# A change to a kernel

A Trainium2 kernel in raw Bass. Each change is traced through the code before it is run; then its result is given, and at the end why.

## The inputs

From the reference program:

~~~python
D_MODEL = 1024
BATCH = 1
SEQ = 512
DEPTH = 2
HEAD_DIM = 64
FOX_HEADS = (3 * D_MODEL) // (8 * HEAD_DIM)
FOX_WIDTH = FOX_HEADS * HEAD_DIM
DIFF_QK_DIM = 32
DIFF_V_DIM = 2 * DIFF_QK_DIM
DIFF_HEADS = D_MODEL // (4 * DIFF_V_DIM)
DIFF_WIDTH = DIFF_HEADS * DIFF_V_DIM
SGU_HEAD_DIM = 64
SGU_WIDTH = D_MODEL - FOX_WIDTH - DIFF_WIDTH
SGU_HEADS = SGU_WIDTH // SGU_HEAD_DIM
CHUNK = 128
Q_BLOCK = 128
IN_COLS = 3 * FOX_WIDTH + FOX_HEADS + 3 * DIFF_WIDTH + 2 * SGU_WIDTH
D_FF = 2816
ALPHA = (2 * DEPTH) ** 0.25
BETA = (8 * DEPTH) ** -0.25
LN_EPS = 1e-5
NEG_INF = -1e30
kernel_name = 'hybrid_fox_diff_sgu_macaron_deepnorm'
_drawn_inputs = setup_inputs
def setup_inputs(seed: int = 0) -> dict:
    key = jax.random.key(seed)
    ks = jax.random.split(key, 32)
    L, D, F = DEPTH, D_MODEL, D_FF
    def nrm(k, shape, scale):
        return jax.random.normal(k, shape, jnp.float32) * scale
    def gain(k, shape):
        return 1.0 + nrm(k, shape, 0.02)
    return {
        'x': nrm(ks[0], (BATCH, SEQ, D), 1.0),
        'ffn_a_w_gate': nrm(ks[1], (L, D, F), D ** -0.5),
        'ffn_a_w_up': nrm(ks[2], (L, D, F), D ** -0.5),
        'ffn_a_w_down': nrm(ks[3], (L, F, D), BETA * F ** -0.5),
        'norm_a_g': gain(ks[4], (L, D)),
        'norm_a_b': nrm(ks[5], (L, D), 0.02),
        'w_in': nrm(ks[6], (L, D, IN_COLS), D ** -0.5),
        'fox_f_bias': jax.random.uniform(ks[7], (L, FOX_HEADS), jnp.float32, 1.0, 4.0),
        'diff_lambda_q1': nrm(ks[8], (L, DIFF_QK_DIM), 0.1),
        'diff_lambda_k1': nrm(ks[9], (L, DIFF_QK_DIM), 0.1),
        'diff_lambda_q2': nrm(ks[10], (L, DIFF_QK_DIM), 0.1),
        'diff_lambda_k2': nrm(ks[11], (L, DIFF_QK_DIM), 0.1),
        'diff_norm_g': gain(ks[12], (L, DIFF_WIDTH)),
        'sgu_norm_g': gain(ks[13], (L, SGU_WIDTH)),
        'sgu_norm_b': nrm(ks[14], (L, SGU_WIDTH), 0.02),
        'sgu_w_s': nrm(ks[15], (L, SGU_HEADS, CHUNK, CHUNK), CHUNK ** -0.5),
        'sgu_b_s': 1.0 + nrm(ks[16], (L, SGU_HEADS, CHUNK), 0.1),
        'w_out': nrm(ks[17], (L, D, D), BETA * D ** -0.5),
        'norm_m_g': gain(ks[18], (L, D)),
        'norm_m_b': nrm(ks[19], (L, D), 0.02),
        'ffn_b_w_gate': nrm(ks[20], (L, D, F), D ** -0.5),
        'ffn_b_w_up': nrm(ks[21], (L, D, F), D ** -0.5),
        'ffn_b_w_down': nrm(ks[22], (L, F, D), BETA * F ** -0.5),
        'norm_b_g': gain(ks[23], (L, D)),
        'norm_b_b': nrm(ks[24], (L, D), 0.02),
    }
def setup_inputs(seed=0):
    import zlib
    import numpy as np
    out = dict(_drawn_inputs(seed))
    spreads = {}
    factors = {'diff_lambda_q1': 2.923,
     'diff_lambda_k1': 7.174,
     'diff_lambda_q2': 3.924,
     'diff_lambda_k2': 3.282,
     'diff_norm_g': 22.378,
     'sgu_norm_g': 32.903,
     'sgu_norm_b': 33.629,
     'sgu_b_s': 2.892}
    for name, (base, spread) in spreads.items():
        noise = np.random.default_rng([zlib.crc32(name.encode()), seed]).standard_normal(out[name].shape)
        drawn = base * np.exp(spread * noise) if base else spread * noise
        out[name] = __import__('jax').numpy.asarray(drawn.astype(out[name].dtype))
    for name, factor in factors.items():
        out[name] = (out[name] * factor).astype(out[name].dtype)
    return out
~~~

## The kernel

This version passes the check below. Parts that the changes do not touch are left out, as marked.

~~~python
from contextlib import ExitStack
import math
import numpy as np
import concourse.bass as bass
from concourse import mybir
ALU = mybir.AluOpType
ACT = mybir.ActivationFunctionType
F32 = mybir.dt.float32
F32R = mybir.dt.float32r
AX = mybir.AxisListType
P = 128
L = 2
D = 1024
S = 512
F = 2816
NT = S // P
NC = D // P
NPAIR = F // P // 2
HD = 64
FOX_H, DIFF_H, SGU_H = 6, 4, 6
FOX_W, DIFF_W, SGU_W = FOX_H * HD, DIFF_H * HD, SGU_H * HD
MIX = DIFF_W + 2 * SGU_W + FOX_H
FOX_P, DIFF_P = FOX_H // 2, DIFF_H // 2
ALPHA = (2 * L) ** 0.25
EPS = 1e-5
NEG = -1e30
SLOPES = [2.0 ** (-8.0 * (h + 1) / DIFF_H) for h in range(DIFF_H)]
LAM_INIT = [0.8 - 0.6 * math.exp(-0.3 * l) for l in range(L)]
C_FQ, C_FK, C_FV, C_FF = 0, FOX_W, 2 * FOX_W, 3 * FOX_W
C_DQ = C_FF + FOX_H
C_DK, C_DV, C_Z = C_DQ + DIFF_W, C_DQ + 2 * DIFF_W, C_DQ + 3 * DIFF_W
NAT_COLS = [[(C_Z + SGU_W, SGU_W), (C_FF, FOX_H), (C_FV, 122)],
            [(C_Z, SGU_W), (C_FV + 122, 128)],
            [(C_FV + 250, 134), (C_DV, DIFF_W)]]
NPROJ = len(NAT_COLS)
NAT_N = [sum(n for _, n in cols) for cols in NAT_COLS]
F_AT = SGU_W
V_PARTS = [(SGU_W + FOX_H, 0, 122), (SGU_W, 122, 128), (0, 250, 390)]
KHALF = NC // 2
NAT_HALF = 256
SLOT = 2 * D
BODIES = FOX_P + DIFF_P
A_FFN, A_NAT, A_QK, A_WO, A_FFN2, A_ALL = (int(x) for x in np.cumsum([0, NPAIR, NPROJ, BODIES, 1, NPAIR]))
B_FFN, B_NAT, B_WO, B_FFN2, B_ALL = (int(x) for x in np.cumsum([0, NPAIR, NPROJ, 2, NPAIR]))
D_FFN, D_WO, D_FFN2, D_ALL = (int(x) for x in np.cumsum([0, NPAIR, 1, NPAIR]))
AU_FFN2, AU_ALL = A_WO, A_ALL - 1
BU_FFN2, BU_ALL = B_WO, B_ALL - 2
PLAIN = 1
SEVENS = NPAIR - PLAIN
Y_WO, Y_FFN2, Y_ALL = PLAIN, PLAIN + 1, 2 * PLAIN + 1
STEPS = 2 * NT
FILL = 3
A_NATS = [A_NAT, A_NAT + 2, A_NAT + 3]
# ... lines 54 to 63 stand in the diff
LATE = [(3, "D", 0), (1, "D", D), (4, "B", 0), (2, "B", D)]
EARLY_BODY = 3
WHOLE = 6
TURNS = {(0, 1): (0, 7), (0, 5): (2, 6), (2, 1): (3, 7), (2, 5): (1, 6)}
TURN_AT = list(TURNS)
FIRST_ITEMS = [(0, 0), (0, 1), (0, 2), (1, 0), (1, 1), (1, 2), (0, 3), (1, 3)]
# ... lines 70 to 76 stand in the diff
OUT_DVE, OUT_ACT = (0, 1, 2), (3,)
SEVEN = [("A11", "B11"), ("S3", "T3"), ("S1", "T1"), ("S2", "T2"), ("A12", "B21"), ("A22", "T4"), ("S4", "B22")]
A_AT = {k: i for i, k in enumerate(("A11", "S3", "S1", "S2", "A12", "A22", "S4"))}
S_AT = {k: i for i, k in enumerate(("S3", "S4", "S1", "S2"))}
B_AT = {k: i for i, k in enumerate(("T1", "B11", "B21", "B22"))}
T_AT = {k: i for i, k in enumerate(("T2", "T3", "T4"))}
AHEAD = 1
IDLE_TURNS = (14, 16)
HELD = 1
BEGUN = 6
HALF_BANKS = [(2, 3, 4, 5), (6, 7, 4, 5)]
SEED_BANKS = (4, 5, 6, 7)
SEED_TILES = (0, 1, 3)
FFN_BANK = [4, 5, 6, 7, 0, 1, 2, 3]
Y_ADDS = (8 - 2 * len(SEED_TILES), 8, 8 - 2 * len(SEED_TILES))
def build(nc, x_in, a_w, b_w, d_w, gb_row, gb_col, mix_row, mix_col, ws_in, lamv, out):
    ctx = ExitStack()
    with ctx:
        def sb(name, shape, dt=F32):
            return ctx.enter_context(nc.sbuf_tensor(name, shape, dt))
        def sem(name):
            return ctx.enter_context(nc.semaphore(name))
        stacks = nc.dram_tensor("stacks", [BODIES, 2, STACK, 4, S], F32, kind="Internal").ap()
        psum = ctx.enter_context(nc.psum_tensor("psum", [P, 8, 512], F32))
        bank = [psum[:, i, :] for i in range(8)]
        raw = {s: sb(f"raw{s}", [P, SLOT]) for s in "ABD"}
        whi = {s: sb(f"whi{s}", [P, SLOT], F32R) for s in "ABD"}
        wlo = {s: sb(f"wlo{s}", [P, SLOT], F32R) for s in "ABD"}
        xhi = sb("xhi", [P, NC, S], F32R)
        xlo = sb("xlo", [P, NC, S], F32R)
        res = sb("res", [P, NT, D])
        nat = sb("nat", [P, NT, D])
        s32 = sb("s32", [P, 4, 512])
        hl = sb("hl", [P, 10, 512], F32R)
        vals = sb("vals", [P, NT, FOX_W + DIFF_W])
        thi = sb("thi", [P, 3 * 512], F32R)
        gbr = sb("gbr", [P, 2, D])
        gbc = sb("gbc", [P, 2, NC])
        mix = sb("mix", [P, MIX + NT * 2 * HD])
        mixc = sb("mixc", [P, SGU_H])
        ident = sb("ident", [P, P])
        identr = sb("identr", [P, P], F32R)
        maskr = sb("maskr", [P, P], F32R)
        since = sb("since", [P, 7 * P])
        alpha = sb("alpha", [P, 1])
        idle = sb("idle", [P, 10])
        free = sb("free", [P, 8])
        ahead = sb("ahead", [P, 16])
        eps = sb("eps", [P, 1])
        qscale = sb("qscale", [P, BODIES])
        half = sb("half", [P, 4 * DIFF_H])
        brow = sb("brow", [P, S], F32R)
        st = sb("st", [P, NT, 2, 6])
        mv = sb("mv", [P, NT, 2])
        ve = sb("ve", [P, NT])
        rstd = sb("rstd", [P, NT])
        nmr0 = sb("nmr0", [P, NT])
        mone = sb("mone", [P, 1])
        nmr = sb("nmr", [P, NT])
        gst = sb("gst", [P, NT, 6])
        gmv = sb("gmv", [P, NT, 2])
        gve = sb("gve", [P, NT])
        grs = sb("grs", [P, NT])
        flog = sb("flog", [P, NT, FOX_H])
        fneg = sb("fneg", [P, NT, FOX_H])
        fexp = sb("fexp", [P, NT, FOX_H])
        fln = sb("fln", [P, NT, FOX_H])
        lf = sb("lf", [P, NT, FOX_H])
        negm = sb("negm", [P, 4])
        rsum = sb("rsum", [P, 4])
        rinv = sb("rinv", [P, STEPS, 2])
        wlam = sb("wlam", [P, STEPS])
        lamp = sb("lamp", [P, L, 2, 2, 32])
        lams = sb("lams", [P, L, 2])
        lame = sb("lame", [P, L, 2])
        nlam = sb("nlam", [P, L])
        olam = sb("olam", [P, L])
        ilam = sb("ilam", [P, L])
        nlam1 = sb("nlam1", [P, 1])
        dms = sb("dms", [P, NT * DIFF_H])
# ... lines 157 to 318 left out
        def is_diff(G):
            return G // STEPS in DIFF_AT
# ... lines 321 to 327 left out
        def count(l, G, m):
            if m == 0:
                return l * ALL + G + 1
            return l * DIFF_P * STEPS + sum(is_diff(g) for g in range(G + 1))
        block = ctx.enter_context(nc.Block())
        @block.sync
        def _(sp):
            w_in_dram = {"A": a_w, "B": b_w, "D": d_w}
            def fill(s, n):
                if s == "A" and isinstance(n, int) and n == 0:
                    for h, half_landed in enumerate((a0_landed, landed["A"])):
                        sp.dma_start(a0_half(raw["A"][:, :], h), a0_half(a_w[0, :, :], h)).then_inc(half_landed, 16)
                    return
                if isinstance(n, int) and n == 0:
                    sp.dma_start(raw[s][:, :], w_in_dram[s][0, :, :]).then_inc(landed[s], 16)
                    return
                sp.wait_ge(lo_ok[s], n + AHEAD)
                sp.dma_start(raw[s][:, :], w_in_dram[s][bass.ds(n, 1), :, :].rearrange("a p n -> (a p) n")).then_inc(landed[s], 16)
            def norm_columns(q):
                sp.dma_start(gbc[:, :, :], gb_col[bass.ds(q, 1), :, :, :].rearrange("a p g c -> (a p) g c")).then_inc(gbc_landed, 16)
            def norm_rows(q):
                sp.dma_start(gbr[:, :, :], gb_row[bass.ds(q, 1), :, :].broadcast_to([P, 2, D])).then_inc(gbr_landed, 16)
            def norm_params(q):
                norm_columns(q)
                if q < 3 * L:
                    norm_rows(q)
            def ffn(l, f):
                a0 = l * A_ALL + (A_FFN2 if f else A_FFN)
                b0 = l * B_ALL + (B_FFN2 if f else B_FFN)
                with sp.Fori(0, NPAIR - 1) as i:
                    fill("A", a0 + i + 1)
                    fill("B", b0 + i + 1)
                    fill("D", l * D_ALL + f * D_FFN2 + i + 1)
                fill("A", a0 + NPAIR)
                q = 3 * l + 2 * f
                sp.wait_ge(res_ok, (q + 1) * NT)
                sp.wait_ge(x32_ok, (q + 1) * 2 * NC)
                norm_params(q + 1)
            sp.dma_start(nat[:, 0:1, :], x_in[:, 0:1, :]).then_inc(x0_landed, 16)
            sp.dma_start(nat[:, 1:2, :], x_in[:, 1:2, :]).then_inc(x_landed, 16)
            fill("A", 0)
            sp.dma_start(res[:, 2:4, :], x_in[:, 2:4, :]).then_inc(x2_landed, 16)
            for l in range(L):
                fill("B", l * B_ALL)
                fill("D", l * D_ALL)
                if l == 0:
                    sp.dma_start(lamp[:, :, :, :, :], lamv.broadcast_to([P, L, 2, 2, 32])).then_inc(lam_landed, 16)
                    sp.wait_ge(pos_ok, 1 + DIFF_H)
                    for b in range(BODIES):
                        for h in range(2):
                            sp.dma_start(stacks[b, h, STACK - 1:STACK, 0:2, :],
                                         vals[0:1, 0:2, 0:S]).then_inc(rows_put, 16)
                            if b in DIFF_AT:
                                i = 2 * DIFF_AT.index(b) + h
                                for m in range(2):
                                    sp.dma_start(stacks[b, h, STACK - 1:STACK, 2 + m, :],
                                                 brow[32 * i:32 * i + 1, :].bitcast(F32)).then_inc(rows_put, 16)
                ffn(l, 0)
                fill("B", l * B_ALL + B_NAT)
                fill("D", l * D_ALL + D_WO)
                sp.wait_ge(tlo_ok, (2 * l + 1) * SEVENS)
                sp.dma_start(mixr, mix_row[bass.ds(l, 1), :].broadcast_to([P, MIX])).then_inc(mix_landed, 16)
                sp.dma_start(mixc[:, :], mix_col[bass.ds(l, 1), :, :].rearrange("a p n -> (a p) n")).then_inc(mix_landed, 16)
                fill("A", l * A_ALL + A_NAT + 1)
                fill("B", l * B_ALL + B_NAT + 1)
                sp.wait_ge(x_ok, (3 * l + 2) * 2 * NC)
                sp.dma_start(wsr, ws_in[bass.ds(l, 1), :, :].rearrange("a p n -> (a p) n")).then_inc(ws_landed, 16)
                def put(b, tile, order, put_ok):
                    for s in range(4):
                        for j, part in enumerate(order):
                            sp.dma_start(stacks[b, s // 2, j * ROWS:(j + 1) * ROWS, tile + s % 2, :],
                                         part[s * ROWS:(s + 1) * ROWS, :].bitcast(F32)).then_inc(put_ok, 16)
                def put_query(b):
                    hi, lo = stage(b)[0:2]
                    sp.wait_ge(qk_ok, (l * BODIES + b) * 2 + 1)
                    put(b, 0, (hi, hi, lo), q_put)
                def put_key(b):
                    hi, lo = stage(b)[2:4]
                    sp.wait_ge(qk_ok, (l * BODIES + b) * 2 + 2)
                    put(b, 2, (hi, lo, hi), k_put)
                fill("A", l * A_ALL + A_NATS[1])
                fill("B", l * B_ALL + B_NAT + 2)
                put_query(0)
                put_key(0)
                fill("A", l * A_ALL + A_NATS[2])
# ... lines 413 to 419 stand in the diff
                sp.wait_ge(res_ok, (3 * l + 2) * NT)
                sp.wait_ge(x32_ok, (3 * l + 2) * 2 * NC)
                norm_params(3 * l + 2)
                fill("A", l * A_ALL + A_QK + 2)
                for b in range(1, BODIES):
                    put_query(b)
                    put_key(b)
                    fill("A", l * A_ALL + A_QK + b + 2)
                    if b == 2:
                        fill("B", l * B_ALL + B_WO + 1)
                fill("D", l * D_ALL + D_FFN2)
                fill("B", l * B_ALL + B_FFN2)
                ffn(l, 1)
            for c in (0, NC // 2):
                sp.wait_ge(out_act, c + NC // 2)
                sp.dma_start(out[:, c:c + NC // 2, 0:HALF], out_half[0][:, c:c + NC // 2, :]).then_inc(out_done, 16)
            for i in range(NT):
                c = slice(2 * i, 2 * i + 2)
                if i in OUT_DVE:
                    sp.wait_ge(out_dve, 2 * OUT_DVE.index(i) + 2)
                else:
                    sp.wait_ge(out_act, NC + 2 * OUT_ACT.index(i) + 2)
                sp.dma_start(out[:, c, HALF:S], out_half[1][:, c, :]).then_inc(out_done, 16)
            sp.wait_ge(out_done, 16 * (2 + NT))
        @block.gpsimd
        def _(pool):
            g = nc.gpsimd
            n = 0
            def done(ins):
                nonlocal n
                n += 1
                ins.then_inc(const_ok, 1)
            g.memset(ident[:, :], 0.0).then_inc(ident_ok, 1)
            pool.wait_ge(ident_ok, 1)
            g.affine_select(out=ident[:, :], in_=ident[:, :], compare_op=ALU.not_equal, fill=1.0, base=0,
                            pattern=[[-1, P]], channel_multiplier=1).then_inc(ident_ok, 1)
            done(g.memset(vals[0:1, 0:2, 0:S], -1.0))
            pool.wait_ge(const_ok, n)
            g.iota(pos, pattern=[[1, S]], base=0, channel_multiplier=0,
                   allow_small_or_imprecise_dtypes=True).then_inc(pos_ok, 1)
            pool.wait_ge(pos_ok, 1)
            done(g.memset(mask, 0.0))
            done(g.memset(since[:, :], 1.0))
            done(g.memset(half[:, :], -0.5))
            done(g.memset(alpha[:, :], ALPHA))
            done(g.memset(eps[:, :], EPS))
            done(g.memset(mone[:, :], -1.0))
            g.memset(rstd[:, :], 1.0).then_inc(rstd_ok, NT)
            g.memset(nmr[:, :], 0.0).then_inc(nmr_ok, NT)
            for l in range(L):
                done(g.memset(olam[:, l:l + 1], 1.0 - LAM_INIT[l]))
                done(g.memset(ilam[:, l:l + 1], LAM_INIT[l]))
            for p in range(BODIES):
                done(g.memset(qscale[:, p:p + 1], (HD // 2) ** -0.5 if p in DIFF_AT else HD ** -0.5))
            pool.wait_ge(const_ok, n)
            done(g.affine_select(out=mask, in_=mask, compare_op=ALU.is_ge, fill=NEG, base=0,
                                 pattern=[[-1, P]], channel_multiplier=1))
            done(g.affine_select(out=since[:, :], in_=since[:, :], compare_op=ALU.is_ge, fill=0.0, base=-3 * P,
                                 pattern=[[1, 7 * P]], channel_multiplier=-1))
            pool.wait_ge(const_ok, n)
            assert n == CONSTS
            def wait_here():
                g.tensor_tensor(idle[:, 1:2], eps[:, :], eps[:, :], ALU.add)
            def scale_gain(q):
                pool.wait_ge(gbr_landed, 16 * q)
                for w in range(2):
                    g.tensor_tensor(gbr[:, w, :], gbr[:, w, :], alpha[:, :].broadcast_to([P, D]), ALU.mult).then_inc(rs_step, 1)
            def residual(l):
                q = 3 * l + 1
                s0 = q * 7
                pool.wait_ge(rs_step, s0 + 2)
                pool.wait_ge(za_ok, 3 * q + 3)
                pool.wait_ge(zd_ok, q + 1)
                pool.wait_ge(x_ok, (q + 1) * 2 * NC)
                def gain(t):
                    g.tensor_tensor(res[:, t, :], nat[:, t, :], gbr[:, 0, :], ALU.mult).then_inc(rs_step, 1)
                def bias(t, k):
                    pool.wait_ge(rs_step, s0 + 2 + k)
                    g.tensor_tensor(res[:, t, :], res[:, t, :], gbr[:, 1, :], ALU.add).then_inc(res_ok, 1)
                def rest():
                    for t in range(NT):
                        bias(t, t + 1)
                    g.memset(idle[:, 2:3], 0.0).then_inc(rs_step, 1)
                for t in range(NT):
                    gain(t)
                return rest
            def root(v, out_, in_, step, k, ready, n_):
                g.tensor_tensor(v, in_, eps[:, :].broadcast_to([P, n_]), ALU.add).then_inc(step, 1)
                pool.wait_ge(step, k)
                g.tensor_tensor(out_, v, half[:, 0:n_], ALU.pow).then_inc(ready, 1)
            def norm(l, j):
                q = 3 * l + j
                for t in range(NT):
                    pool.wait_ge(mv_ok, NT * q + t + 1)
                    g.tensor_tensor(ve[:, t:t + 1], mv[:, t, 1:2], eps[:, :], ALU.add).then_inc(ve_ok, 1)
                    g.tensor_tensor(nmr0[:, t:t + 1], mv[:, t, 0:1], mone[:, :], ALU.mult).then_inc(nmr_step, 1)
                    pool.wait_ge(ve_ok, NT * q + t + 1)
                    g.tensor_tensor(rstd[:, t:t + 1], ve[:, t:t + 1], half[:, 0:1], ALU.pow).then_inc(rstd_ok, 1)
                    pool.wait_ge(nmr_step, NT * q + t + 1)
                    pool.wait_ge(rstd_ok, NT * q + t + 5)
                    g.tensor_tensor(nmr[:, t:t + 1], nmr0[:, t:t + 1], rstd[:, t:t + 1], ALU.mult).then_inc(nmr_ok, 1)
            wait_here()
            for l in range(L):
                scale_gain(3 * l + 1)
                norm(l, 0)
                residual_rest = residual(l)
                pool.wait_ge(ws_landed, 16 * l + 16)
                wait_here()
                g.affine_select(out=wsr, in_=wsr, compare_op=ALU.is_ge, fill=0.0, base=0,
                                pattern=[[0, SGU_H], [1, P]], channel_multiplier=-1).then_inc(ws_tri, 1)
                pool.wait_ge(gmv_ok, NT * l + NT)
                root(gve[:, :], grs[:, :], gmv[:, :, 1], gve_ok, l + 1, grs_ok, NT)
                residual_rest()
                def half_lo(s, h, ready, n, lo_done):
                    pool.wait_ge(ready, n)
                    c = slice(h * D, h * D + D)
                    g.tensor_tensor(wlo[s][:, c], raw[s][:, c], whi[s][:, c].bitcast(F32), ALU.subtract).then_inc(lo_done, 1)
                def query_half(b):
                    half_lo("A", 0, qw_hi_ok, l * BODIES + b, qw_ok)
                def key_half(b):
                    half_lo("A", 1, hi_ok["A"], l * A_ALL + A_QK + b + 1, lo_ok["A"])
                def load_stack(b, h):
                    n = l * BODIES + b + 1
                    pool.wait_ge(q_put, 16 * 12 * n)
                    pool.wait_ge(k_put, 16 * 12 * n)
                    if b:
                        G = (b - 1) * STEPS + (h + 1) * NT - 1
                        pool.wait_ge(s_done[1 if is_diff(G) else 0], count(l, G, 1 if is_diff(G) else 0))
                    else:
                        pool.wait_ge(y_done, (l * Y_ALL + Y_WO) * 8 + AHEAD)
                    for lo, hi in ((STACK - 1, STACK), (0, STACK - 1)):
                        g.dma_start(stack[h][lo:hi, :, :], stacks[b, h, lo:hi, :, :]).then_inc(stacked[h], 16)
                def norm_root(p):
                    c = slice(p * STEPS, p * STEPS + STEPS)
                    pool.wait_ge(dms_ok, l * DIFF_P + p + 1)
                    root(dve_[:, c], drs[:, c], dms[:, c], dve_ok, l * DIFF_P + p + 1, drs_ok, STEPS)
                pool.wait_ge(rows_put, 16 * 18)
                pool.wait_ge(c_put, 16 * 2 * FOX_H * (l + 1))
                load_stack(0, 0)
                load_stack(0, 1)
                query_half(1)
                key_half(1)
                query_half(2)
                key_half(2)
                for h, lo_done in enumerate((None, lo_ok["B"])):
                    pool.wait_ge(hi_ok["B"], l * B_ALL + B_WO + 1)
                    c = slice(h * D, h * D + D)
                    ins = g.tensor_tensor(wlo["B"][:, c], raw["B"][:, c], whi["B"][:, c].bitcast(F32), ALU.subtract)
                    if lo_done:
                        ins.then_inc(lo_done, 1)
                for b in range(EARLY_BODY):
                    if b - 1 in DIFF_AT:
                        norm_root(DIFF_AT.index(b - 1))
                    load_stack(b + 1, 0)
# ... lines 574 to 582 stand in the diff
                half_lo("B", 0, hi_ok["B"], l * B_ALL + B_WO + 2, bw_ok)
                half_lo("B", 1, hi_ok["B"], l * B_ALL + B_WO + 2, lo_ok["B"])
                pool.wait_ge(hi_ok["A"], l * A_ALL + A_FFN2 + 1)
                g.tensor_tensor(wlo["A"][:, :], raw["A"][:, :], whi["A"][:, :].bitcast(F32),
                                ALU.subtract).then_inc(lo_ok["A"], 1)
                norm(l, 1)
                if l < L - 1:
                    scale_gain(3 * l + 3)
                norm(l, 2)
        @block.scalar
        def _(act):
            a = nc.scalar
            def split(s, n):
                act.wait_ge(landed[s], n * 16 + 16)
                a.activation(whi[s][:, :], raw[s][:, :], ACT.Copy).then_inc(hi_ok[s], 1)
            def split_half(n, h, step):
                if h == 0:
                    act.wait_ge(landed["A"], n * 16 + 16)
                t = slice(h * D, h * D + D)
                a.activation(whi["A"][:, t], raw["A"][:, t], ACT.Copy).then_inc(step, 1)
            def first_tile(h):
                if h == 0:
                    act.wait_ge(a0_landed, 16)
                    ready = a0_hi
                else:
                    act.wait_ge(landed["A"], 16)
                    ready = hi_ok["A"]
                a.activation(a0_half(whi["A"][:, :], h), a0_half(raw["A"][:, :], h), ACT.Copy).then_inc(ready, 1)
            def turn_z(q, b_fill, y):
                act.wait_ge(gbc_landed, 16 * q)
                for h in range(2):
                    for c in range(NC):
                        act.wait_ge(turned, q * NC + h * NT + c // 2 + 1)
                        if h == 1:
                            act.wait_ge(x_ok, q * 2 * NC + c + 1)
                        b = bank[half_banks(q, h)[c // 2]]
                        a.activation(x32[c], b[:, (c % 2) * HALF:(c % 2) * HALF + HALF], ACT.Identity, bias=gbc[:, 1, c:c + 1],
                                     scale=gbc[:, 0, c:c + 1]).then_inc(x32_ok, 1)
                    if h == 0 and q:
                        normalise(q, (2,))
                        if not after_ffn(q):
                            act.wait_ge(y_done, y * 8 + AHEAD)
                            split("B", b_fill)
            def turn_x():
                def columns(h, c):
                    act.wait_ge(turned, h * NT + c // 2 + 1)
                    if h == 1:
                        act.wait_ge(x_ok, c + 1)
                    b = bank[HALF_BANKS[h][c // 2]]
                    a.activation(x32[c], b[:, (c % 2) * HALF:(c % 2) * HALF + HALF], ACT.Copy).then_inc(x32_ok, 1)
                act.wait_ge(pos_ok, 1)
                for h in range(DIFF_H):
                    a.activation(brow[32 * h:32 * h + 1, :], pos, ACT.Copy, scale=-SLOPES[h]).then_inc(pos_ok, 1)
                for c in range(NC):
                    if c in (2, NC // 2):
                        first_tile(c // 2 - 1)
                    columns(0, c)
                act.wait_ge(landed["B"], 16)
                a.activation(a0_half(whi["B"][:, :], 0), a0_half(raw["B"][:, :], 0), ACT.Copy).then_inc(b0_hi, 1)
                a.activation(a0_half(whi["B"][:, :], 1), a0_half(raw["B"][:, :], 1), ACT.Copy).then_inc(hi_ok["B"], 1)
                for c in range(NC):
                    columns(1, c)
                for t in range(NT):
                    a.activation(res[:, t, :], (nat if t < 2 else res)[:, t, :], ACT.Copy, scale=ALPHA).then_inc(res_ok, 1)
            def normalise(q, tiles):
                for t in tiles:
                    act.wait_ge(nmr_ok, NT * q + t + 1)
                    if after_ffn(q) and t < 2:
                        a.activation(nat[:, t, :].rearrange("p (a n) -> p a n", a=2), psum[:, 4 + 2 * t:6 + 2 * t, :], ACT.Identity,
                                     bias=nmr[:, t:t + 1], scale=rstd[:, t:t + 1]).then_inc(za_ok, 1)
                    else:
                        a.activation(nat[:, t, :], res[:, t, :], ACT.Identity, bias=nmr[:, t:t + 1],
                                     scale=rstd[:, t:t + 1]).then_inc(za_ok, 1)
            def ffn(l, f):
                if (l, f) == (0, 0):
                    turn_x()
                else:
                    turn_z(3 * l + 2 * f, l * B_ALL + f * B_FFN2, l * Y_ALL + f * Y_FFN2)
                def seed(t):
                    b = FFN_BANK[2 * t]
# ... lines 663 to 733 left out
            for l in range(L):
                ffn(l, 0)
                turn_z(3 * l + 1, l * B_ALL + B_NAT, l * Y_ALL + Y_WO)
                def query(b):
                    act.wait_ge(q_done, l * BODIES + b + 1)
                    if b:
                        act.wait_ge(q_put, 16 * 12 * (l * BODIES + b))
                    a.activation(stage(b)[0], bank[6][:, :], ACT.Copy, scale=qscale[:, b:b + 1]).then_inc(qhi_ok, 1)
                def key(b):
                    act.wait_ge(used["A"], l * AU_ALL + A_QKS[b] + 1)
                    if b:
                        act.wait_ge(k_put, 16 * 12 * (l * BODIES + b))
                    a.activation(stage(b)[2], bank[7][:, :], ACT.Copy).then_inc(khi_ok, 1)
                def query_half(b):
                    if b > 1:
                        act.wait_ge(q_done, l * BODIES + b)
# ... lines 750 to 825 left out
                for G in range(ALL):
                    b, k = divmod(G, STEPS)
# ... lines 828 to 833 left out
                    if k == 0 and b + 1 < BODIES:
# ... lines 835 to 842 left out
                    if b == BODIES - 1:
                        if k in LATE_TURNS:
                            y_hi(LATE_TURNS[k])
                        if k in (NT, NT + 1):
                            act.wait_ge(s_done[0], count(l, ALL - STEPS + NT - 1, 0))
# ... lines 848 to 869 left out
        def _(pe):
# ... lines 871 to 1045 left out
            def project(l, b):
                n = l * A_ALL + A_QKS[b]
                for g in range(2):
                    if g == 0 and b:
                        pe.wait_ge(qw_ok, l * BODIES + b)
                    else:
                        pe.wait_ge(lo_ok["A"], n + 1 + AHEAD)
                    if b:
                        pe.wait_ge(qk_ok, (l * BODIES + b - 1) * 2 + g + 1)
# ... lines 1055 to 1067 left out
            def turn_y(l, i):
                if i < len(EARLY):
# ... lines 1070 to 1072 left out
                    pe.wait_ge(qk_ok, (l * BODIES + at[0] + 1) * 2 + (3 if at[1] > NT else 2))
                else:
                    b = 1 + 2 * (i % 2)
                    c = LATE[i - len(EARLY)][0]
                    if i < len(EARLY) + 2:
                        pe.wait_ge(mixp_ok, (l + 1) * DIFF_P * STEPS)
                if i >= len(EARLY) + 2:
                    pe.wait_ge(yt_ok, l * NC + i - 1)
                if c < FOX_P:
                    pe.wait_ge(o_ok, l * ALL + (PAIRS.index(c) + 1) * STEPS + AHEAD)
                elif c < FOX_P + DIFF_P:
                    pe.wait_ge(y_ok, l * DIFF_P + c - FOX_P + 1 + AHEAD)
# ... lines 1085 to 1098 left out
            def early(l):
                pe.wait_ge(qk_ok, (l + 1) * BODIES * 2 - 1)
                pe.wait_ge(yt_ok, l * NC + len(EARLY))
                pe.wait_ge(lo_ok["B"], l * B_ALL + B_WO + 1 + AHEAD)
                for slot in range(4 * STEPS):
                    if slot in EARLY_SLOTS:
                        u, n = EARLY_ITEMS[EARLY_SLOTS.index(slot)]
                        if (u, n) == (0, 2):
                            pe.wait_ge(qw_ok, (l + 1) * BODIES)
                        if (u, n) == (0, 3):
                            pe.wait_ge(lo_ok["A"], l * A_ALL + A_WO + 1 + AHEAD)
                        if (u, n) == (1, 0):
                            pe.wait_ge(qk_ok, (l + 1) * BODIES * 2)
                        early_output(l, u, n)
                    yield
            def heads(l):
                def scores(G):
                    b, k = divmod(G, STEPS)
# ... lines 1117 to 1119 left out
                    if t == 0:
                        pe.wait_ge(stacked[hh], 32 * (l * BODIES + b + 1))
                    maps = 2 if is_diff(G) else 1
                    for m in range(maps):
# ... lines 1124 to 1126 left out
                        for n in (range(2) if maps == 1 else (m,)):
                            t_.matmul(bank[i][:, 0:n_], tile[0:STACK, n, t * P:t * P + P], tile[0:STACK, 2 + n, 0:n_],
# ... lines 1129 to 1139 left out
                def values(G):
                    b, k = divmod(G, STEPS)
# ... lines 1142 to 1148 left out
                for G in range(ALL):
                    b, k = divmod(G, STEPS)
# ... lines 1151 to 1161 left out
                    if b == BODIES - 1 and k in LATE_TURNS:
                        turn_y(l, LATE_TURNS[k])
# ... lines 1164 to 1190 left out
            for l in range(L):
                ffn(l, 0)
                def natural(j, halved=False):
# ... lines 1194 to 1218 left out
                    if j == 2:
                        pe.wait_ge(nat_free["B"], l * NT + AHEAD)
                        pe.wait_ge(qk_ok, l * BODIES * 2 + 2)
# ... lines 1222 to 1282 left out
        def _(dve):
# ... lines 1284 to 1576 left out
            for l in range(L):
# ... lines 1578 to 1588 left out
                def query(b):
                    dve.wait_ge(qhi_ok, l * BODIES + b + 1)
                    v.scalar_tensor_tensor(out=stage(b)[1], in0=bank[6][:, :], scalar=qscale[:, b:b + 1],
                                           in1=f32(stage(b)[0]), op0=ALU.mult, op1=ALU.subtract).then_inc(qk_ok, 1)
                def key(b):
                    dve.wait_ge(khi_ok, l * BODIES + b + 1)
# ... lines 1595 to 1652 left out
                def rms(p, stage):
                    pair = l * DIFF_P + p
                    lo = Y_DIFF + p * 2 * HD
                    yd = nat[:, :, lo:lo + 2 * HD]
                    if stage == 0:
                        dve.wait_ge(o_ok, l * ALL + (DIFF_AT[p] + 1) * STEPS + AHEAD)
                        v.scalar_tensor_tensor(out=sq[:, :, :], in0=yd, scalar=1.0 / HD, in1=yd, op0=ALU.mult,
                                               op1=ALU.mult).then_inc(sq_ok, 1)
                    elif stage == 1:
                        dve.wait_ge(sq_ok, pair + 1)
                        v.tensor_reduce(dms[:, p * STEPS:p * STEPS + STEPS], sq[:, :, :].rearrange("p t (h n) -> p (t h) n", n=HD),
                                        AX.X, ALU.add).then_inc(dms_ok, 1)
                    elif stage == 2:
                        dve.wait_ge(drs_ok, pair + 1)
                        for t in range(NT):
                            yt = yd[:, t, :].rearrange("p (h n) -> p h n", n=HD)
                            i = p * STEPS + 2 * t
# ... lines 1670 to 1683 left out
                def inverse(G):
                    dve.wait_ge(exp_ok[0], count(l, G, 0))
                    i = 2 * (G % 2)
                    v.reciprocal(rinv[:, G % STEPS, 0:1], rsum[:, i:i + 1]).then_inc(rinv_ok, 1)
                def mix(G):
                    i = 2 * (G % 2)
                    j = G % STEPS
# ... lines 1691 to 1700 left out
                def output(G):
                    b, j = divmod(G, STEPS)
# ... lines 1703 to 1712 left out
                for G in range(ALL):
                    b, k = divmod(G, STEPS)
# ... lines 1715 to 1722 left out
                    if G - EARLY_BODY * STEPS in ADD_STEP:
                        early_add(ADD_STEP[G - EARLY_BODY * STEPS])
                    if is_diff(G):
                        mix(G)
                    if k == 0 and b + 1 < BODIES and not last_key:
# ... lines 1728 to 1732 left out
                    if b == BODIES - 1 and k - 1 in LATE_TURNS:
                        y_lo(LATE_TURNS[k - 1])
                    at = k - 1 if b == BODIES - 1 else k
                    if b in RMS_AT and at in RMS_AT[b]:
                        rms(DIFF_AT.index(b - 1), RMS_AT[b].index(at))
                inverse(ALL - 1)
                output(ALL - 2)
                y_lo(LATE_TURNS[STEPS - 1])
# ... lines 1741 to 1760 left out
CONSTS = 7 + 2 * L + BODIES + 2
def lay_out(i):
# ... lines 1763 to 1772 left out
    for l in range(L):
# ... lines 1774 to 1786 left out
        pairs = np.concatenate([qk(C_FQ, C_FK, FOX_P), qk(C_DQ, C_DK, DIFF_P)])[PAIRS]
# ... lines 1788 to 1820 left out
~~~

## The check

Each version is built for the chip and then run in the instruction-level simulator with its race detector on. The run must end, and the outputs must be finite and agree with the reference within bounds. A version can fail by a data race, a semaphore race, a deadlock, NaN or inf, wrong values, a read of memory that it has not written, or a refusal by the build. The simulator fills memory that was never written with NaN and refuses most reads of bytes that still belong to an earlier tile. The race detector takes semaphore waits and drains, with what follows from them, as order. Queue order serves between TensorE's matmuls and transposes, except in the row-tile case below; on another engine it does not order a compute instruction's write after an earlier compute instruction's read, whatever the distance. It also counts as data races, when nothing orders them, two engines on one PSUM bank and 32-partition quadrant, reads included; two matmuls from different row tiles of one tiling mode into one bank and quadrant; and two Pool instructions in which different Q7 cores both read or both write the same 16 partitions, the cores being counted from each operand's start partition. A wait on an engine's compute instruction covers its earlier compute instructions. Most reads of SBUF or PSUM bytes last written under another tensor's name are refused, padding included.

## Change 1, to the kernel above

~~~diff
--- before.py
+++ after.py
@@ -54,10 +54,11 @@
 A_QKS = [A_NAT + 1] + [A_QK + b for b in range(1, BODIES)]
 NAT_ORDER = [None, [4, 5, 6, 7, 0, 1, 2, 3], [4, 5, 6, 0, 1, 2, 3, 7]]
 NAT_BANK = [0, 0, 4]
-DIFF_AT = [1, 3]
+DIFF_AT = [0, 2]
+FOX_AT = [b for b in range(BODIES) if b not in DIFF_AT]
 PAIRS = [FOX_P + DIFF_AT.index(b) if b in DIFF_AT else b // 2 for b in range(BODIES)]
 ALL = BODIES * STEPS
-RMS_AT = {2: (2, 3, 4, 6), 4: (2, 3, 4, 5)}
+RMS_AT = {1: (2, 3, 4, 6), 3: (2, 3, 4, 6)}
 ROWS = 32
 STACK = 3 * ROWS + 1
 EARLY = [(7, "B", 0), (0, "B", D), (5, "A", 0), (6, "A", D)]
@@ -70,7 +71,7 @@
 EARLY_ITEMS = FIRST_ITEMS + [(u, n) for u in range(2, 8) for n in range(len(EARLY) if u < WHOLE else 2)]
 EARLY_SLOTS = [i for i in range(4 * STEPS) if i not in (19, 21, 29, 31)]
 ADD_STEP = {(EARLY_SLOTS[EARLY_ITEMS.index((u, len(EARLY) - 1))] + 1) // 2: u for u in range(WHOLE)}
-LATE_TURNS = {1: 4, 2: 5, STEPS - 1: 6}
+LATE_TURNS = {1: 4, 3: 5, STEPS - 1: 6}
 LATE_BANK = [0, 2, 6, 7, 4, 5, 6, 7]
 HALF = S // 2
 OUT_BANKS = [(4, 5, 6, 7), (0, 1, 4, 5)]
@@ -413,7 +414,7 @@
                 sp.wait_ge(c_ok, l + 1)
                 for h in range(FOX_H):
                     for j in range(2):
-                        sp.dma_start(stacks[h // 2 * 2, h % 2, STACK - 1:STACK, 2 + j, :],
+                        sp.dma_start(stacks[FOX_AT[h // 2], h % 2, STACK - 1:STACK, 2 + j, :],
                                      brow[32 * j + h:32 * j + h + 1, :].bitcast(F32)).then_inc(c_put, 16)
                 fill("B", l * B_ALL + B_WO)
                 fill("A", l * A_ALL + A_QK + 1)
@@ -574,9 +575,9 @@
                     query_half(b + 3)
                     load_stack(b + 1, 1)
                     key_half(b + 3)
+                norm_root(DIFF_P - 1)
                 load_stack(BODIES - 1, 0)
                 load_stack(BODIES - 1, 1)
-                norm_root(DIFF_P - 1)
                 pool.wait_ge(s_done[0], count(l, ALL - 1, 0))
                 half_lo("D", 0, hi_ok["D"], l * D_ALL + D_WO + 1, dw_ok)
                 half_lo("D", 1, hi_ok["D"], l * D_ALL + D_WO + 1, lo_ok["D"])
~~~

### Trace

1. The hunks in order.
- `DIFF_AT` goes from [1, 3] to [0, 2], and the new `FOX_AT` is [1, 3, 4]. `RMS_AT` is keyed 1 and 3. These move `PAIRS`, `is_diff`, `count`, `qscale`, the slope rows and some of the `o_ok` thresholds.
- `LATE_TURNS` moves turn 5 from k=2 to k=3 (bank 3, `yt_ok`).
- The `c_put` DMAs target `stacks[FOX_AT[h // 2], ...]`.
- Pool's `norm_root(DIFF_P - 1)` moves ahead of the two loads of body 4 (`dms_ok`, `drs_ok`, `stacked`).

2. `PAIRS`: b=0 gives 3, b=1 gives 1//2=0, b=2 gives 4, b=3 gives 1, b=4 gives 2. So [3,0,4,1,2] is a permutation, and `np.concatenate(...)[PAIRS]` orders the query/key weights by it. `qscale` uses the same membership test. Fox heads 0..5 have pairs 0,0,1,1,2,2, landing in bodies 1,3,4. These agree.

3. Are all last rows of `stacks` written? Row `STACK - 1`, entries 0:2, gets -1 for all five bodies. Entries 2 and 3 come from the slopes for bodies 0 and 2 and from `c_put` for 1, 3 and 4. The rows count is 10 + 2*2*2 = 18, matching `rows_put, 16 * 18`; `c_put` stays at 12 DMAs against `16 * 2 * FOX_H`. The old expression `h // 2 * 2` would have hit bodies 0, 2, 4; the hunk removes that. Both waits precede `load_stack(0, 0)`, so no row is read unwritten.

4. Stack reuse. `load_stack(1, 0)` has G=3, now differential, so it waits `s_done[1]` at `count(0,3,1)` = 4. `load_stack(2, 0)` has G=11, fox: `s_done[0]` at 12. For layer 1, body 1: 16+4 = 20. Map 1 follows map 0 in TensorE program order, and the Trainium skill's TensorE page has matmuls completing in that order, so both reads are covered.

5. Pair 0 statistics. In body 1, k=2 (G=10), stage 0 waits `o_ok` at 8+AHEAD. The tail `output(ALL - 2)` suggests a lag of two, so `output(7)` falls at G=9. Stage 1 at k=3 raises `dms_ok` to 1. Pool's iteration b=1 has `b - 1` = 0 in `DIFF_AT` and calls `norm_root(0)` before `load_stack(2, 0)`. Before it stand `load_stack(1, ·)` (s_done to G=7) and `key_half(3)`. Could DVE at k=4 block them? They need weight splits whose place on ScalarE is not printed; formerly the chain was `key_half(4)` with rms in body 2, the same distance shifted by one body.

6. Pair 1. In body 3, DVE stage 2 at k=4 (G=28) needs `drs_ok` 2. Left after body 4's loads, `norm_root(1)` would wait behind `load_stack(4, 1)`, whose G=31 lies after DVE's blocked step: a cycle. The moved call precedes it. The new order is `key_half(5)`, `norm_root(1)` (dms from G=27), then loads on G=27 and G=31. TensorE's early item (0, 3), slot 6, needs `key_half(5)` by body 3 step 3 anyway. Loads of body 4 wait for the scores of G=27 and G=31, before any need at G=32. No cycle here.

7. Early turns. `TURNS[(2, 5)]` is turn 3, c=0: `o_ok` at (1+1)*8+1 = 17, sixteen real outputs, finished around G=17; the turn is at G=21. The others are c=7, 5, 6, with no head dependency. Banks 7 and 6 are the projection banks, used under every body type.

8. Late turns. Turn 4 (c=3) wants `y_ok` 1+AHEAD, ready since body 1. Turn 5 (c=1) wants `o_ok` at (3+1)*8+1 = 33, so outputs through G=31, expected in DVE's G=33; at k=3 TensorE stands at G=35. DVE's `y_lo(5)` moves with it through `k - 1`, to k=4. Does slot 23, still active, clash? The turn writes bank 3, freed by `mixp_ok` at 16, all mixes being in bodies 0 and 2. The banks of `early_output` are not printed. Turn 6 (k=7, c=4) wants `yt_ok` 5 and `y_ok` 2+AHEAD, the latter met in body 3. Turn order 4, 5, 6 is unchanged.

9. Body 0 now reads values at columns 384..511, from `V_PARTS[2]`, where fox pair 0 needed only 0..127 from parts 0 and 1. Is that part ready, and are `nlam` and the mix buffers ready at G=0? The waits in `values` and `mix` and the placement of natural group 2's evacuation are left out. Likewise `sq`, `drs` and `dve_` are placed in omitted lines, and rms now touches them one body earlier. Nothing printed shows a fault.

10. Weighing: every printed count, row and order follows the new body order, and the Pool move breaks the cycle it would otherwise meet. The riskiest access is body 0's read of the differential values, whose closing wait is unseen. The riskiest printed access is the last-row load, closed by `pool.wait_ge(c_put, 16 * 2 * FOX_H * (l + 1))`. A pass is expected, with a hidden race the main alternative.

Verdict before the run: it passes the check (chance of passing: 71 in 100).

### Result

The version passed the check. It also gave the right result on a Trainium2 chip.

## Why change 1 passed

A near version produced NaN or inf:

~~~text
NonfiniteError: stacks has 1024 nan elements, 50%
~~~

From that version to this one:

~~~diff
--- before.py
+++ after.py
@@ -56,4 +56,5 @@
 NAT_BANK = [0, 0, 4]
 DIFF_AT = [0, 2]
+FOX_AT = [b for b in range(BODIES) if b not in DIFF_AT]
 PAIRS = [FOX_P + DIFF_AT.index(b) if b in DIFF_AT else b // 2 for b in range(BODIES)]
 ALL = BODIES * STEPS
@@ -414,5 +415,5 @@
                 for h in range(FOX_H):
                     for j in range(2):
-                        sp.dma_start(stacks[h // 2 * 2, h % 2, STACK - 1:STACK, 2 + j, :],
+                        sp.dma_start(stacks[FOX_AT[h // 2], h % 2, STACK - 1:STACK, 2 + j, :],
                                      brow[32 * j + h:32 * j + h + 1, :].bitcast(F32)).then_inc(c_put, 16)
                 fill("B", l * B_ALL + B_WO)
@@ -575,7 +576,7 @@
                     load_stack(b + 1, 1)
                     key_half(b + 3)
+                norm_root(DIFF_P - 1)
                 load_stack(BODIES - 1, 0)
                 load_stack(BODIES - 1, 1)
-                norm_root(DIFF_P - 1)
                 pool.wait_ge(s_done[0], count(l, ALL - 1, 0))
                 half_lo("D", 0, hi_ok["D"], l * D_ALL + D_WO + 1, dw_ok)
~~~

The easiest place to break is the last row of each stack, whose entries 2 and 3 have two sources. Bodies in `DIFF_AT` get slope rows; the others get forget-gate rows under `c_put`.

With `DIFF_AT = [0, 2]`, slopes fill bodies 0 and 2, and `FOX_AT` is [1, 3, 4], so `stacks[FOX_AT[h // 2], h % 2, STACK - 1:STACK, 2 + j, :]` fills the rest. The near version kept `h // 2 * 2`, which writes bodies 0, 2 and 4. Entries 2 and 3 of bodies 1 and 3 stayed unwritten, while all 12 DMAs still met the `c_put` wait.

One last-row load carries 4 × 512 = 2048 elements, and two unwritten entries are 1024, the message's 50%. Body 1's load is the likely first reader. That unwritten memory is NaN comes from the checker. In the old order [1, 3], `h // 2 * 2` gave exactly the fox bodies.

The near version also left `norm_root(DIFF_P - 1)` behind `load_stack(BODIES - 1, 1)`, which waits for G=31, while DVE would want `drs_ok` 2 at G=28. That likely cycle was not run. The passing version calls it before both loads.

The trace in hindsight. The forecast was right. Step 3 decided it: it checks all five bodies' last rows, the 10 + 8 = 18 count, and that the old expression hits 0, 2 and 4, which is the near version's fault.

Step 10 is true of the order but incomplete where it says the last-row load is "closed by" `pool.wait_ge(c_put, 16 * 2 * FOX_H * (l + 1))`. The near version kept that wait and still read NaN; the wait closes only the order, and the `FOX_AT` index makes the right rows written.

Step 6's fault, the late `norm_root`, is absent from the passing version; its cycle was not run. Steps 5, 8 and 9 rested on left-out lines: weight splits, the banks of `early_output`, value and mix waits, placement of `sq`, `drs` and `dve_`. The pass settles those doubts for the check, and the chip gave the right result.

To carry over. When a list that assigns roles to loop bodies is permuted, recompute every arithmetic index that encoded the old order and list which rows each writer fills; a semaphore count met in full does not show that the right rows were written. Also check that each producer in a blocking queue still precedes waits that depend on its consumer.
